# A change to a kernel

A Trainium2 kernel in Tile. Each change is traced through the code before it is run; then its result is given, and at the end why.

## The inputs

From the reference program:

~~~python
D_MODEL = 1024
BATCH = 1
SEQ = 1024
DEPTH = 1
DEC_BATCH = 8
DEC_SEQ = 1
PAST_LEN = 2048
PAGE_SIZE = 128
WINDOW = 128
ATT_BLOCK = 128
HEAD_DIM = 64
N_Q_HEADS = 8
N_KV_HEADS = 2
GQA_GROUP = N_Q_HEADS // N_KV_HEADS
ATT_WIDTH = N_Q_HEADS * HEAD_DIM
KV_WIDTH = N_KV_HEADS * HEAD_DIM
N_BUCKETS = 32
MAX_DISTANCE = WINDOW
M_HEADS = 4
M_DV = (D_MODEL // 2) // M_HEADS
M_DK = M_DV // 2
M_WIDTH = M_HEADS * M_DV
M_QK_WIDTH = M_HEADS * M_DK
MLSTM_CHUNK = 64
D_FF = -(-8 * D_MODEL // (3 * 256)) * 256
N_IN = ATT_WIDTH + 2 * KV_WIDTH + 2 * M_QK_WIDTH + 2 * M_WIDTH + 2 * M_HEADS + 2 * D_MODEL
EPS = 1e-6
NEG = -1e30
kernel_name = 'hybrid_swa_sink_mlstm_decoder_step'
_drawn_inputs = setup_inputs
def setup_inputs(seed: int = 0) -> dict:
    key = jax.random.key(seed)
    ks = jax.random.split(key, 24)
    f32 = jnp.float32
    def nrm(k, shape, scale):
        return scale * jax.random.normal(k, shape, f32)
    win_buf = min(WINDOW, PAST_LEN)
    b_if = jnp.stack([nrm(ks[9], (DEPTH, M_HEADS), 0.1),
                      jnp.linspace(3.0, 6.0, M_HEADS)[None, :] + nrm(ks[10], (DEPTH, M_HEADS), 0.1)], axis=1)
    return {
        'x_prompt': nrm(ks[0], (BATCH, SEQ, D_MODEL), 1.0),
        'x_sample': nrm(ks[1], (DEC_BATCH, DEC_SEQ, D_MODEL), 1.0),
        'cache_k_win': nrm(ks[2], (DEPTH, DEC_BATCH, win_buf, N_KV_HEADS, HEAD_DIM), 1.0),
        'cache_v_win': nrm(ks[3], (DEPTH, DEC_BATCH, win_buf, N_KV_HEADS, HEAD_DIM), 1.0),
        'state_mlstm_C': nrm(ks[4], (DEPTH, DEC_BATCH, M_HEADS, M_DV, M_DK), 0.1),
        'state_mlstm_n': nrm(ks[5], (DEPTH, DEC_BATCH, M_HEADS, M_DK), 0.1),
        'state_mlstm_m': nrm(ks[6], (DEPTH, DEC_BATCH, M_HEADS), 1.0),
        'rel_bias': nrm(ks[7], (N_BUCKETS, N_Q_HEADS), 0.1),
        'w_in': nrm(ks[8], (DEPTH, D_MODEL, N_IN), D_MODEL ** -0.5),
        'b_if': b_if,
        'sinks': nrm(ks[11], (DEPTH, N_Q_HEADS), 0.5),
        'g_attn_norm': 1.0 + nrm(ks[12], (DEPTH, D_MODEL), 0.05),
        'g_head': 1.0 + nrm(ks[13], (DEPTH, M_WIDTH), 0.05),
        'w_att_out': nrm(ks[14], (DEPTH, ATT_WIDTH, D_MODEL), ATT_WIDTH ** -0.5),
        'w_mlstm_out': nrm(ks[15], (DEPTH, M_WIDTH, D_MODEL), M_WIDTH ** -0.5),
        'w_out': nrm(ks[16], (DEPTH, D_MODEL, D_MODEL), D_MODEL ** -0.5),
        'g_ffn_norm': 1.0 + nrm(ks[17], (DEPTH, D_MODEL), 0.05),
        'w_gate': nrm(ks[18], (DEPTH, D_MODEL, D_FF), D_MODEL ** -0.5),
        'w_up': nrm(ks[19], (DEPTH, D_MODEL, D_FF), D_MODEL ** -0.5),
        'w_down': nrm(ks[20], (DEPTH, D_FF, D_MODEL), D_FF ** -0.5),
        'g_final': 1.0 + nrm(ks[21], (D_MODEL,), 0.05),
    }
def setup_inputs(seed=0):
    import zlib
    import numpy as np
    out = dict(_drawn_inputs(seed))
    spreads = {}
    factors = {'rel_bias': 7.089, 'sinks': 8.0, 'g_head': 3.493}
    for name, (base, spread) in spreads.items():
        noise = np.random.default_rng([zlib.crc32(name.encode()), seed]).standard_normal(out[name].shape)
        drawn = base * np.exp(spread * noise) if base else spread * noise
        out[name] = __import__('jax').numpy.asarray(drawn.astype(out[name].dtype))
    for name, factor in factors.items():
        out[name] = (out[name] * factor).astype(out[name].dtype)
    return out
~~~

## The kernel

This version passes the check below. Parts that the changes do not touch are left out, as marked.

~~~python
import math
from contextlib import ExitStack
import numpy as np
import concourse.bass as bass
import concourse.tile as tile
from concourse import mybir
from concourse._compat import with_exitstack
F32 = mybir.dt.float32
F32R = mybir.dt.float32r
BF16 = mybir.dt.bfloat16
AF = mybir.ActivationFunctionType
ALU = mybir.AluOpType
AX = mybir.AxisListType
PSUM = bass.MemoryType.PSUM
DRAM = bass.MemoryType.DRAM
P = 128
D = 1024
NP = 1024
NS = 8
NT = NP + NS
CW = 344
NCH = 3
CHUNKS = (0, 344), (344, 688), (688, 1032)
KD = D // P
NB = NP // P
DFF = 2816
NEG = -1e30
EPS = 1e-6
PARTS = [5, 5, 5, 5, 2]
FIRST = 4
MS = (11, 2, 5)
AS = (6, 4, 2, 1, 2, 1)
ROWS = 8
PER_M = 4.85
Z_OFF = [0, 1, 2, 2, 3, 4, 0]
LAST = (4, 5)
WARM = (17, 3, 3, 4)
START = 4
PER_A = 2.7
AHEAD = 1
LEAD = 1
A_OFF = [0, 2, 3]
EVERY = (2, 2)
ET = mybir.EngineType
IN_ORDER = (ET.PE, ET.SP, ET.Pool)
C_Q, C_K, C_V, C_MQ, C_MK, C_MV, C_O, C_I, C_GA, C_GM = (
    0, 512, 640, 768, 1024, 1280, 1792, 2304, 2312, 3336)
def _bucket(dist):
    n = np.maximum(dist, 0)
    nf = np.maximum(n, 1).astype(np.float32)
    big = 16 + (np.log(nf / np.float32(16)) / np.float32(math.log(8.0)) * np.float32(16)).astype(np.int32)
    return np.where(n < 16, n, np.minimum(big, 31))
def _shape_constants():
    c0 = np.zeros((P, 512), np.float32)
    i = np.arange(P)
    c0[:, 0:128] = np.eye(P, dtype=np.float32)
    c0[:, 128:256] = np.where(i[None, :] >= i[:, None], 0.0, NEG)
    c0[:, 256:384] = 1.0
    c0[:, 384:512] = (i[None, :] // 4 == i[:, None] // 4)
    c1 = np.zeros((33, 512), np.float32)
    x = np.arange(384)
    dist = 255 - x
    ok = (dist >= 0) & (dist < P)
    c1[_bucket(dist)[ok], x[ok]] = 1.0
    c1[32, 0:384][~ok] = NEG
    ds = np.where(i == 0, 0, P - i)
    c1[_bucket(ds), 384 + i] = 1.0
    return c0, c1
@with_exitstack
def decoder_step(ctx, tc, x_prompt, x_sample, cache_k, cache_v, st_c, st_n, st_m, rel_bias, w_in, b_if, sinks,
                 g_attn, g_head, w_att, w_ml, w_out, g_ffn, w_gate, w_up, w_down, g_final, c0, c1,
                 y_prompt, y_sample, p_kw, p_vw, p_c, p_n, p_m, s_kw, s_vw, s_c, s_n, s_m):
    nc = tc.nc
    pe, act, dve, pool, sp = nc.tensor, nc.scalar, nc.vector, nc.gpsimd, nc.sync
    kp = ctx.enter_context(tc.tile_pool(name="kp", bufs=1))
    up = ctx.enter_context(tc.tile_pool(name="up", bufs=20))
    hp = ctx.enter_context(tc.tile_pool(name="hp", bufs=4))
    tp = ctx.enter_context(tc.tile_pool(name="tp", bufs=11))
    wp = ctx.enter_context(tc.tile_pool(name="wp", bufs=2))
    mp = ctx.enter_context(tc.tile_pool(name="mp", bufs=2))
    pg = ctx.enter_context(tc.tile_pool(name="pg", bufs=3, space=PSUM))
    pa = ctx.enter_context(tc.tile_pool(name="pa", bufs=3, space=PSUM))
    pt = ctx.enter_context(tc.tile_pool(name="pt", bufs=2, space=PSUM))
    dp = ctx.enter_context(tc.tile_pool(name="dp", bufs=1, space=DRAM))
    def U(name, dt=F32, shape=None):
        return up.tile(shape or [P, NT], dt, tag="u", name=name)
    def T(name, shape, dt=F32):
        return tp.tile(shape, dt, tag="t", name=name)
    def S(name, shape, bufs=None):
        return mp.tile(shape, F32, tag="s_" + name, name=name, **({"bufs": bufs} if bufs else {}))
    def ps_g(name):
        return pg.tile([P, 512], F32, tag="g", name=name)
    def ps_a(name):
        return pa.tile([P, 512], F32, tag="a", name=name)
    def ps_t(name):
        return pt.tile([P, 512], F32, tag="t", name=name)
    def tt(eng, out, a, b, op):
        return eng.tensor_tensor(out=out, in0=a, in1=b, op=op)
    x_tok = [x_prompt[0, t * P:(t + 1) * P, :] for t in range(NB)] + [x_sample.rearrange("b s d -> (b s) d")]
    rows = [P] * NB + [NS]
    xs = []
    cst = kp.tile([P, 512], F32, name="cst")
    graw = kp.tile([12, P], F32, name="graw")
    ident, maskT, ones, grp4 = (cst[:, i * 128:(i + 1) * 128] for i in range(4))
    nhalf = kp.tile([P, 4], F32, name="nhalf")
    dve.memset(nhalf, -0.5)
    warm = kp.tile([P, 1], F32, name="warm")
    dve.memset(warm, 0.0)
    act.dma_start(cst[:, 0:P], c0[:, 0:P])
    act.activation(warm, warm, AF.Exp)
    gbc = U("gbc", shape=[P, D])
    act.dma_start(gbc, g_attn[0].partition_broadcast(P))
    wz = kp.tile([P, 512], BF16, name="wz")
    dve.memset(wz, 0.0)
    wps = ps_g("warm")
    def keep_warm(n):
        for _ in range(n):
            pe.matmul(wps, wz[:, 0:P], wz, start=True, stop=True)
    keep_warm(WARM[0])
    def x_load(t):
        xt = U(f"x{t}", shape=[P, D])
        sp.dma_start(xt[0:rows[t], :], x_tok[t])
        xs.append(xt)
    class Slice:
        def __init__(self, name, nk, srcs, width=P):
            self.name, self.nk, self.srcs, self.width = name, nk, srcs, width
        def view(self, t):
            return t[:, 0:self.nk * self.width].rearrange("p (k c) -> p k c", c=self.width)
        own = False
        def load(self):
            self.st = U("ws_" + self.name, shape=[P, 8 * P]) if self.own else wp.tile([P, 8 * P], F32, tag="ws", name="ws_" + self.name)
            for dst, src in self.srcs:
                sp.dma_start(dst(self.view(self.st)), src)
        def parts(self):
            if self.own:
                return [U(n + self.name, F32R, [P, 8 * P]) for n in ("wh_", "wl_")]
            return [wp.tile([P, 8 * P], F32R, tag=n, name=n + "_" + self.name) for n in ("wh", "wl")]
        def split(self):
            hi, lo = self.parts()
            n = self.nk * self.width
            m = 1 if n < 1024 else 2
            for i in range(m):
                ns = slice(i * n // m, (i + 1) * n // m)
                split(hi[:, ns], lo[:, ns], self.st[:, ns])
            self.w = self.view(hi), self.view(lo)
    whole = lambda t: t
    def wcols(w, r0, nk, c, name, width=P):
        return Slice(name, nk, [(whole, w[r0:r0 + nk * P, c:c + width].rearrange("(k p) c -> p k c", p=P))], width=width)
    def gemm(ps, w, rhs, cs, tick=None):
        n = len(rhs)
        o = ps[:, 0:cs.stop - cs.start]
        for k in range(n):
            hh, hl = rhs[k]
            if len(w) == 1:
                passes = [(w[0], hl), (w[0], hh)]
            else:
                passes = [(w[1], hh), (w[0], hl), (w[0], hh)]
            for i, (a, b) in enumerate(passes):
                pe.matmul(o, a[:, k, :], b[:, cs], start=(k == 0 and i == 0), stop=(k == n - 1 and i == len(passes) - 1))
            if tick:
                tick()
    def split(hi, lo, src):
        act.activation(hi, src, AF.Copy)
        tt(dve, lo, src, hi.bitcast(F32), ALU.subtract)
    wi = w_in[0]
    def head_slice(base, name):
        return wcols(wi, 0, KD, base, name)
    def q_slice(i):
        def src(kv):
            a = C_Q + kv * 256 + i * 64
            return wi[:, a:a + 64].rearrange("(k p) c -> p k c", p=P)
        return Slice(f"q{i}", KD, [(lambda t: t[:, :, 0:64], src(0)), (lambda t: t[:, :, 64:128], src(1))])
    class GateSlice(Slice):
        def __init__(self):
            Slice.__init__(self, "if", KD, [(whole, wi[:, C_I:C_I + 8].rearrange("(k p) c -> p k c", p=P))], width=8)
        def split(self):
            big, hi = self.parts()
            pool.memset(big.bitcast(F32), 0.0)
            split(hi[:, 0:64], hi[:, 64:128], self.st[:, 0:64])
            big = big.rearrange("p (k c) -> p k c", c=P)
            for q in range(4):
                dve.tensor_copy(big[:, :, 32 * q:32 * q + 4],
                                hi[:, 64 * (q // 2):64 * (q // 2) + 64].rearrange("p (k c) -> p k c", c=8)[:, :, 4 * (q % 2):4 * (q % 2) + 4].bitcast(F32))
            self.w = (big,)
    def att_slice(j):
        def src(kv):
            return w_att[0][kv * 256:kv * 256 + 256, j * P:(j + 1) * P].rearrange("(i d) c -> d i c", d=64)
        return Slice(f"wa{j}", 4, [(lambda t: t[0:64], src(0)), (lambda t: t[64:128], src(1))])
    class Side:
        def __init__(self):
            self.gens = []
        def add(self, *g):
            self.gens.extend(g)
        def step(self, n):
            while n > 0 and self.gens:
                try:
                    next(self.gens[0])
                    n -= 1
                except StopIteration:
                    self.gens.pop(0)
        def drain(self):
            self.step(1 << 30)
    side = Side()
    mark = []
    line = set()
    def main_line(f, *a):
        n = len(nc.cur_bb.bb.instructions)
        f(*a)
        line.update(range(n, len(nc.cur_bb.bb.instructions)))
    class Tile:
        def __init__(self, prods, evac, per=0.0, before=None, pre=None):
            self.prods, self.evac, self.per, self.before, self.pre = prods, evac, per, before, pre
    def run(tiles, jobs, tail):
        sl = [p[0] for t in tiles for p in t.prods] + tail
        queue = [w for w in sl if not w.own]
        for t in range(4):
            x_load(t)
        for i in range(FIRST):
            sl[i].load()
            x_load(4 + i)
        x_load(8)
        loads, splits = queue[2:], queue[2:]
        norm_a(0)
        norm_a(1)
        norm_b(0)
        v0 = norm_t(0)
        keep_warm(WARM[1])
        norm_b(1)
        v1 = norm_t(1)
        keep_warm(WARM[2])
        norm_a(2)
        norm_c(0, v0)
        norm_b(2)
        v2 = norm_t(2)
        keep_warm(WARM[3])
        norm_c(1, v1)
        sl[0].split()
        norm_c(2, v2)
        sl[1].split()
        loads.pop(0).load()
        loads.pop(0).load()
        side.add(skewed([(t,) for t in range(3, NB + 1)], [norm_a, norm_b, norm_t, norm_c], [0, 1, 2, 3]), small_loads())
        acc = [0.0]
        last = {}
        for n, (t, c) in enumerate(jobs):
            last[t] = n
        started = set()
        for n, (t, c) in enumerate(jobs):
            tile_ = tiles[t]
            if t not in started:
                started.add(t)
                if tile_.before:
                    tile_.before()
            if tile_.pre:
                tile_.pre(c)
            rate = tile_.per / sum(len(rhs) for _, rhs in tile_.prods)
            def tick():
                acc[0] += rate
                if acc[0] >= 1.0 - 1e-9:
                    acc[0] -= 1.0
                    side.step(1)
            pss = []
            for i, (w, rhs) in enumerate(tile_.prods):
                ps = ps_g(f"{w.name}_{c}")
                gemm(ps, w.w, rhs, slice(*CHUNKS[c]), tick)
                pss.append(ps)
                done = t == len(tiles) - 1 and i + 1 == len(tile_.prods)
                if done:
                    main_line(tile_.evac, c, *pss)
                if last[t] == n and splits and not w.own:
                    main_line(splits.pop(0).split)
                    if loads:
                        loads.pop(0).load()
            if not done:
                main_line(tile_.evac, c, *pss)
            if n + 2 < FIRST:
                sl[n + 2].split()
            if n + 1 == START:
                mark.append(len(nc.cur_bb.bb.instructions))
    def call(f, *a):
        f(*a)
        yield
    def rstd(v):
        dve.tensor_scalar(v, v, 1.0 / D, EPS, op0=ALU.mult, op1=ALU.add)
        tt(pool, v, v, nhalf[0:v.shape[0], 0:v.shape[1]], ALU.pow)
    hhw = [hp.tile([P, 4, NT], F32R, tag="h", name=f"hh{g}") for g in range(2)]
    hlw = [hp.tile([P, 4, NT], F32R, tag="h", name=f"hl{g}") for g in range(2)]
    h = [(hhw[k // 4][:, k % 4, :], hlw[k // 4][:, k % 4, :]) for k in range(KD)]
    tiles, jobs, tail = [], [], []
    def norm_a(t):
        n = rows[t]
        ss = S("xss", [P, 1], 4)
        jk = T(f"xq{t}", [P, D], BF16)
        act.activation(jk[0:n, :], xs[t][0:n, :], AF.Square, accum_out=ss[0:n, :])
        rstd(ss[0:n, :])
        xs[t] = (xs[t], ss)
    def norm_b(t, _=None):
        n = rows[t]
        xt, ss = xs[t]
        dve.scalar_tensor_tensor(out=xt[0:n, :], in0=xt[0:n, :], scalar=ss[0:n, 0:1], in1=gbc[0:n, :], op0=ALU.mult, op1=ALU.mult)
    def norm_t(t, _=None):
        n = rows[t]
        xt = xs[t][0]
        vs = []
        for g in range(2):
            tps = (ps_t if t % 2 else ps_a)(f"xT{t}_{g}")
            v = tps.rearrange("p (k t) -> p k t", k=4)[:, :, 0:n]
            for j in range(4):
                pe.transpose(v[:, j], xt[0:n, (4 * g + j) * P:(4 * g + j + 1) * P], ident[0:n, 0:n])
            vs.append(v)
        return vs
    def norm_c(t, vs):
        ts_ = slice(t * P, t * P + rows[t])
        for g in range(2):
            split(hhw[g][:, :, ts_], hlw[g][:, :, ts_], vs[g])
    gcol = kp.tile([P, 12], F32, name="gcol")
    def gcol_job():
        gps = ps_t("gps")
        pe.transpose(gps[:, 0:12], graw, ident[0:12, 0:12])
        dve.tensor_copy(gcol, gps[:, 0:12])
        yield
    gb = kp.tile([P, 1], F32, name="gb")
    pool.dma_start(gb[64:68, :], b_if[0, 0, :].rearrange("(h o) -> h o", o=1))
    pool.dma_start(gb[96:100, :], b_if[0, 1, :].rearrange("(h o) -> h o", o=1))
    ra, rb_, rc, rd_, re_, rw = (U("row" + n) for n in "abcdew")
    igr, lfr, rst, br, mr = ra, rb_, rc, rd_, re_
    def if_evac(c, ps):
        cs = slice(*CHUNKS[c])
        n = cs.stop - cs.start
        t = T(f"ifb{c}", [P, n])
        act.activation(t[0:4, :], ps[64:68, 0:n], AF.Identity, bias=gb[64:68, :])
        act.activation(t[32:36, :], ps[96:100, 0:n], AF.Identity, bias=gb[96:100, :])
        tt(dve, igr[0:4, cs], ps[0:4, 0:n], t[0:4, :], ALU.add)
        tt(dve, ra[32:36, cs], ps[32:36, 0:n], t[32:36, :], ALU.add)
    mq = [U(f"mq{j}") for j in range(2)]
    mk = [U(f"mk{j}") for j in range(2)]
    mv = [U(f"mv{j}") for j in range(4)]
    def gate_rows():
        q4 = slice(32, 36)
        z, e, w1, l1 = ra, rb_, rc, rd_
        act.activation(e[q4, :], z[q4, :], AF.Abs)
        act.activation(e[q4, :], e[q4, :], AF.Exp, scale=-1.0)
        dve.tensor_scalar(w1[q4, :], e[q4, :], 1.0, None, op0=ALU.add)
        act.activation(l1[q4, :], w1[q4, :], AF.Ln)
        dve.scalar_tensor_tensor(out=e[q4, :], in0=w1[q4, :], scalar=-1.0, in1=e[q4, :], op0=ALU.add, op1=ALU.subtract)
        act.activation(w1[q4, :], l1[q4, :], AF.Exp, scale=-1.0)
        tt(dve, e[q4, :], e[q4, :], w1[q4, :], ALU.mult)
        tt(dve, l1[q4, :], l1[q4, :], e[q4, :], ALU.subtract)
        dve.scalar_tensor_tensor(out=lfr[0:4, :], in0=z[q4, :], scalar=0.0, in1=l1[q4, :], op0=ALU.min, op1=ALU.subtract)
        h4 = slice(0, 4)
        dve.tensor_tensor_scan(br[h4, 0:NP], rst[h4, 0:NP], lfr[h4, 0:NP], 0.0, op0=ALU.mult, op1=ALU.add)
        dve.tensor_tensor_scan(mr[h4, 0:NP], lfr[h4, 0:NP], igr[h4, 0:NP], 0.0, op0=ALU.add, op1=ALU.max)
        sp.dma_start(p_m[0, 0, :].rearrange("(h o) -> h o", o=1), mr[h4, NP - 1:NP])
        mprev = kp.tile([4, 8], F32, name="mprev")
        dve.memset(mprev[:, 0:1], 0.0)
        ch = lambda t: t[h4, 0:NP].rearrange("p (c t) -> p c t", t=P)
        bm = rst
        dve.tensor_copy(mprev[:, 1:8].unsqueeze(2), ch(mr)[:, 0:7, P - 1:P])
        tt(dve, bm[h4, 0:NP], br[h4, 0:NP], mr[h4, 0:NP], ALU.subtract)
        tt(dve, rw[h4, 0:NP], igr[h4, 0:NP], br[h4, 0:NP], ALU.subtract)
        bme = kp.tile([4, 8], F32, name="bme")
        dve.tensor_copy(bme.unsqueeze(2), ch(bm)[:, :, P - 1:P])
        bc = lambda t: t.unsqueeze(2).to_broadcast([4, 8, P])
        ex = br
        tt(dve, ch(ex), ch(rw), bc(bme), ALU.add)
        act.activation(rw[32:36, 0:NP], ex[h4, 0:NP], AF.Exp)
        act.activation(rw[96:100, 0:NP], mr[h4, 0:NP], AF.Exp, scale=-1.0)
        ex2 = mr
        tt(dve, ch(ex2), ch(bm), bc(mprev), ALU.add)
        act.activation(rw[64:68, 0:NP], ex2[h4, 0:NP], AF.Exp)
        dec = kp.tile([4, 8], F32, name="dec")
        tt(dve, dec, mprev, bme, ALU.add)
        act.activation(dec, dec, AF.Exp)
        d_bm = dp.tile([4, NP], F32, name="d_bm")
        d_dec = dp.tile([4, 8], F32, name="d_dec")
        pool.dma_start(d_bm, bm[h4, 0:NP])
        pool.dma_start(d_dec, dec)
        d_int = dp.tile([4, NP], F32, name="d_int")
        pool.dma_start(d_int, rw[64:68, 0:NP])
        decc = kp.tile([P, 2, 8], F32, name="decc")
        for j in range(2):
            for u in range(2):
                pool.dma_start(decc[64 * u:64 * u + 64, j, :], d_dec[2 * j + u:2 * j + u + 1, :].to_broadcast([64, 8]))
        yield
        cols = kp.tile([P, NB, 4, 4], F32, name="cols")
        for g in range(2):
            ps = ps_t(f"mc{g}")
            for j in range(4):
                pe.transpose(ps[:, j * P:(j + 1) * P], rw[:, (4 * g + j) * P:(4 * g + j + 1) * P], ident)
            for j in range(4):
                dve.tensor_copy(cols[:, 4 * g + j], ps[:, j * P:(j + 1) * P].rearrange("p (q r) -> p q r", r=32)[:, :, 0:4])
        ps3 = ps_t("sp3")
        pe.transpose(ps3[0:NS, 0:4], igr[0:4, NP:NT], ident[0:4, 0:4])
        pe.transpose(ps3[0:NS, 4:8], lfr[0:4, NP:NT], ident[0:4, 0:4])
        gs = kp.tile([NS, 8], F32, name="gs")
        act.copy(gs, ps3[0:NS, 0:8])
        yield d_bm, decc, cols, gs, d_int
    hm = [U(f"hm{j}") for j in range(4)]
    cst_c = [kp.tile([P, P + 1], F32, name=f"cst{j}") for j in range(2)]
    ahead = {}
    def mlstm_z(c):
        if c in ahead:
            return ahead.pop(c)
        t0 = slice(c * P, (c + 1) * P)
        bmb = T(f"bmb{c}", [P, 4, P])
        sp.dma_start(bmb, rows_out[0][:, t0].partition_broadcast(P))
        kq = T(f"kq{c}", [P, 4, P])
        if c > 0:
            iv = rows_out[4].rearrange("(j u) t -> u j t", u=2)[:, :, t0]
            for u in range(2):
                sp.dma_start(kq[64 * u:64 * u + 64, 2:4, :], iv[u].unsqueeze(0).to_broadcast([64, 2, P]))
        return bmb, kq
    def mlstm_w(c, st):
        bmb, kq = st
        t0 = slice(c * P, (c + 1) * P)
        col = rows_out[2][:, c]
        main_line(tt, dve, bmb, bmb, maskT.unsqueeze(1).to_broadcast([P, 4, P]), ALU.add)
        for hd in range(4):
            act.activation(bmb[:, hd, :], bmb[:, hd, :], AF.Exp, bias=col[:, 0, hd:hd + 1])
        if c > 0:
            for j in range(2):
                main_line(tt, dve, kq[:, 2 + j, :], kq[:, 2 + j, :], mq[j][:, t0], ALU.mult)
        return bmb, kq, col
# ... lines 424 to 458 left out
    def mlstm_u(c, st):
# ... lines 460 to 465 left out
        for j in range(2):
            ups = ps[:, j * 129:(j + 1) * 129]
            if c == 0:
                dve.tensor_copy(cst_c[j], ups)
            else:
                dve.scalar_tensor_tensor(out=cst_c[j], in0=cst_c[j], scalar=rows_out[1][:, j, c:c + 1], in1=ups,
                                         op0=ALU.mult, op1=ALU.add)
        return num, col
    def mlstm_c(c, st):
# ... lines 475 to 480 left out
        jk = mp.tile([P, P], BF16, tag="s_jk", name=f"mj{c}")
# ... lines 482 to 489 left out
    def mlstm_d(c, num):
        t0 = slice(c * P, (c + 1) * P)
        hps = ps_t(f"mh{c}")
        for hd in range(4):
            pe.transpose(hps[:, hd * P:(hd + 1) * P], num[:, hd, 0:P], ident)
        for hd in range(4):
            act.copy(hm[hd][:, t0], hps[:, hd * P:(hd + 1) * P])
    def mlstm_state_out():
        for j in range(2):
            ps = ps_t(f"co{j}")
            pe.transpose(ps[:, 0:P], cst_c[j][:, 0:P], ident)
            o = T("co", [P, P])
            act.copy(o, ps[:, 0:P])
            sp.dma_start(p_c[0, 0, 2 * j:2 * j + 2].rearrange("h v d -> v h d"), o.rearrange("p (h d) -> p h d", d=64))
            sp.dma_start(p_n[0, 0, 2 * j:2 * j + 2].rearrange("h (d o) -> (h d) o", o=1), cst_c[j][:, P:P + 1])
    def mlstm_sample():
# ... lines 506 to 517 left out
        dq = dp.tile([NS, 4, 64], F32, name="dq")
        dk = dp.tile([NS, 4, 64], F32, name="dk")
        dv = dp.tile([NS, 512], F32, name="dv")
        dg = dp.tile([2, NS, 4], F32, name="dg")
# ... lines 522 to 542 left out
        cs = [cc, cc2]
# ... lines 544 to 588 left out
        dh = dp.tile([P, 32], F32, name="dh")
# ... lines 590 to 602 left out
    sink = kp.tile([P, 8], F32, name="sink")
    nsink = kp.tile([P, 8], F32, name="nsink")
    sinks_s = kp.tile([64, 1], F32, name="sinks_s")
    bias_s = kp.tile([64, P], F32, name="bias_s")
    rb = kp.tile([33, 8], F32, name="rb")
# ... lines 608 to 610 left out
    def small_loads():
# ... lines 612 to 615 left out
        pool.dma_start(oh, c1)
        rows_in.append(oh)
        pool.memset(rb[32:33, :], 1.0)
        pool.dma_start(rb[0:32, :], rel_bias)
# ... lines 620 to 627 left out
    def bias_tables():
        oh = rows_in[0]
        rb8 = kp.tile([32, 8, 8], F32, name="rb8")
# ... lines 631 to 636 left out
        d_t = dp.tile([8, 384], F32, name="d_t")
        pool.dma_start(d_t, trow)
        d_b = dp.tile([8, P, 385], F32, name="d_b")
# ... lines 640 to 650 left out
    def k_parts():
        ka.extend(U(f"ka{kv}", F32R) for kv in range(2))
        kl.append(U("kl", F32R))
        t = slice(0, NP)
        for kv in range(2):
            src = slice(64 * kv, 64 * kv + 64)
            for o in range(2):
                act.activation(ka[kv][64 * o:64 * o + 64, t], kT[src, t], AF.Copy)
            tt(dve, kl[0][src, t], kT[src, t], ka[kv][src, t].bitcast(F32), ALU.subtract)
# ... lines 660 to 673 left out
    def q_parts(i, bp):
        z = T(f"az{i}_{bp}", [P, 2, 256], F32R)
        for kv in range(2):
            hs, ls = (slice(64 * o, 64 * o + 64) for o in (kv, 1 - kv))
            q = qT[i][hs, 2 * bp * P:(2 * bp + 2) * P]
            act.activation(z[hs, kv], q, AF.Copy)
            tt(dve, z[ls, kv], q, z[hs, kv].bitcast(F32), ALU.subtract)
        zq[i, bp] = z
    def attn_a(i, bp):
# ... lines 683 to 685 left out
        mx = S("amx", [P, 4], 3)
        nks = [P if 2 * bp + u == 0 else 2 * P for u in range(2)]
        spss = [ps_a(f"as{i}_{bp}_{kv}") for kv in range(2)]
        for u in range(2):
# ... lines 690 to 720 left out
    def attn_c(i, bp, st):
        prs, nks = st
        pTs = []
        for u in range(2):
# ... lines 725 to 730 left out
            pT = T(f"apt{i}_{bp}_{u}", [P, 512])
            cp = act.copy if u == 0 else dve.tensor_copy
            if nkb == 2:
                cp(pT, tps)
            else:
                for kv in range(2):
                    cp(pT[:, 256 * kv:256 * kv + P], tps[:, 256 * kv:256 * kv + P])
            pTs.append(pT)
        return pTs, nks
    def attn_d(i, bp, st):
        pTs, nks = st
        yps = ps_a(f"ay{i}_{bp}")
        for u in range(2):
            b, nkb = 2 * bp + u, nks[u] // P
            for kb in range(nkb):
                for kv in range(2):
                    o = 64 * kv
                    c = (2 * kv + kb) * P
                    pe.matmul(yps[o:o + 64, u * P:(u + 1) * P], vtok[:, b + 1 - nkb + kb, o:o + 64], pTs[u][:, c:c + P],
                              start=(kb == 0), stop=(kb == nkb - 1))
        act.copy(yat[i][:, 2 * bp * P:(2 * bp + 2) * P], yps[:, 0:256])
    def skewed(units, stages, offs):
        st = {}
        for t in range(len(units) + max(offs)):
            for o, f in zip(offs, stages):
                if 0 <= t - o < len(units):
                    u = units[t - o]
                    st[u] = f(*u, st[u]) if u in st else f(*u)
                    yield
    def among(main, sub, every):
        n = 0
        for _ in main:
            n += 1
            if n % every == 0:
                next(sub, None)
            yield
        yield from sub
    def attn_sample():
        sc = slice(NP, NT)
        ks = U("ks", shape=[P, NS, P])
        vs = U("vs", shape=[P, NS, P])
        sp.dma_start(ks[1:P, :, :], cache_k[0, :, 1:P].rearrange("b j k d -> j b (k d)"))
        sp.dma_start(vs[1:P, :, :], cache_v[0, :, 1:P].rearrange("b j k d -> j b (k d)"))
        ps = ps_t("snew")
        pe.transpose(ps[0:NS, 0:P], kT[:, sc], ident)
        pe.transpose(ps[0:NS, P:2 * P], vT[:, sc], ident)
        new = T("snewt", [NS, 2 * P])
        act.copy(new, ps[0:NS, 0:2 * P])
        pool.dma_start(ks[0:1, :, :], new[:, 0:P])
        pool.dma_start(vs[0:1, :, :], new[:, P:2 * P])
        for dst, src, o in ((s_kw, cache_k, 0), (s_vw, cache_v, P)):
            pool.dma_start(dst[0, :, 0:P - 1], src[0, :, 1:P])
            pool.dma_start(dst[0, :, P - 1].rearrange("b k d -> b (k d)"), new[:, o:o + P])
        for _ in range(AS[0]):
            yield
        kst = U("kst", shape=[P, NS, P])
        for g in range(2):
            ps = ps_t(f"kst{g}")
            for j in range(4):
                pe.transpose(ps[:, j * P:(j + 1) * P], ks[:, 4 * g + j, :], ident)
            act.copy(kst[:, 4 * g:4 * g + 4, :], ps.rearrange("p (b d) -> p b d", d=P))
        for _ in range(AS[1]):
            yield
        qb = S("qb", [P, NS, 8], 1)
        pool.memset(qb, 0.0)
        for i in range(4):
            pool.tensor_copy(qb[0:64, :, i], qT[i][0:64, sc])
            pool.tensor_copy(qb[64:128, :, 4 + i], qT[i][64:128, sc])
        for _ in range(AS[2]):
            yield
        ps = ps_t("ssT")
        for b in range(NS):
            pe.matmul(ps[:, 8 * b:8 * b + 8], kst[:, b, :], qb[:, b, :], start=True, stop=True)
        sT = S("sT", [P, 64], 1)
        act.copy(sT, ps[:, 0:64])
        for _ in range(AS[3]):
            yield
        ps = ps_t("ss")
        pe.transpose(ps[0:64, 0:P], sT, ident)
        pr = S("spr", [64, P], 1)
        c = S("sc4", [64, 4], 1)
        dve.tensor_tensor_reduce(out=pr, in0=ps[0:64, 0:P], in1=bias_s, scale=1.0, scalar=NEG, op0=ALU.add, op1=ALU.max,
                                 accum_out=c[:, 0:1])
        tt(dve, c[:, 0:1], c[:, 0:1], sinks_s, ALU.max)
        tt(dve, c[:, 2:3], sinks_s, c[:, 0:1], ALU.subtract)
        dve.tensor_scalar(c[:, 0:1], c[:, 0:1], -1.0, None, op0=ALU.mult)
        act.activation(pr, pr, AF.Exp, bias=c[:, 0:1], accum_out=c[:, 1:2])
        act.activation(c[:, 2:3], c[:, 2:3], AF.Exp)
        tt(dve, c[:, 1:2], c[:, 1:2], c[:, 2:3], ALU.add)
        dve.reciprocal(out=c[:, 1:2], in_=c[:, 1:2])
        dve.tensor_scalar(pr, pr, c[:, 1:2], None, op0=ALU.mult)
        for _ in range(AS[4]):
            yield
        ps = ps_t("spt")
        pe.transpose(ps[:, 0:64], pr, ident[0:64, 0:64])
        pT = S("spT", [P, 64], 1)
        act.copy(pT, ps[:, 0:64])
        for _ in range(AS[5]):
            yield
        ps = ps_t("spv")
        for b in range(NS):
            pe.matmul(ps[:, 8 * b:8 * b + 8], vs[:, b, :], pT[:, 8 * b:8 * b + 8], start=True, stop=True)
        pv = ps[:, 0:64].rearrange("p (b h) -> p h b", h=8)
        for i in range(4):
            dve.tensor_copy(yat[i][0:64, sc], pv[0:64, i, :])
            dve.tensor_copy(yat[i][64:128, sc], pv[64:128, 4 + i, :])
    def w1(base, name):
        return wcols(wi, 0, KD, base, name)
    def plain(sl, dst, scale, per, before=None):
        def evac(c, ps):
            a, b = CHUNKS[c]
            act.activation(dst[:, a:b], ps[:, 0:b - a], AF.Copy, scale=scale)
        tiles.append(Tile([(sl, h)], evac, per, before))
    rows_out = []
    def rows_job():
        g = gate_rows()
        next(g)
        for _ in range(ROWS):
            yield
        main_line(lambda: rows_out.extend(next(g)))
        for c in range(AHEAD):
            ahead[c] = mlstm_z(c)
        yield
    tiles.append(Tile([(GateSlice(), h)], if_evac, 5))
    plain(w1(C_MQ, "mq0"), mq[0], 1.0, 5)
    plain(w1(C_MQ + P, "mq1"), mq[1], 1.0, 5)
    plain(w1(C_MK, "mk0"), mk[0], 0.125, 5)
    plain(w1(C_MK + P, "mk1"), mk[1], 0.125, 1.5, lambda: side.add(gcol_job(), bias_tables(), rows_job()))
    for j in range(4):
        plain(w1(C_MV + j * P, f"mv{j}"), mv[j], 1.0, 1)
    def mlstm_start():
        main = skewed([(c,) for c in range(NB)], [mlstm_z, mlstm_a, mlstm_b, mlstm_u, mlstm_c, mlstm_d, mlstm_w], Z_OFF)
        side.add(among(main, mlstm_sample(), EVERY[0]), call(mlstm_state_out), call(k_parts), *[call(q_parts, 0, n) for n in range(LEAD)])
    def attn_start():
        side.drain()
        v_tokens()
        main = skewed([(i, bp) for i in range(4) for bp in range(4)], [attn_a, attn_c, attn_d], A_OFF)
        side.add(among(main, attn_sample(), EVERY[1]))
    plain(w1(C_K, "k"), kT, 1.0, PER_M, mlstm_start)
    plain(w1(C_V, "v"), vT, 1.0, PER_M)
    for i in range(4):
        plain(q_slice(i), qT[i], 0.125, PER_M if i < 2 else PER_A, attn_start if i == 2 else None)
    zo = [None] * 4
    def head_gate(j, cs):
        dve.scalar_tensor_tensor(out=hm[j][:, cs], in0=hm[j][:, cs], scalar=gcol[:, 8 + j:9 + j], in1=zo[j][:, cs], op0=ALU.mult, op1=ALU.mult)
    def o_tile(j):
        def before():
            zo[j] = U(f"zo{j}")
        def evac(c, ps):
            cs = slice(c * CW, (c + 1) * CW)
            z = zo[j][:, cs]
            if c == 0:
                act.activation(z, ps[:, 0:CW], AF.Exp, scale=-1.0)
                dve.tensor_scalar(z, z, 1.0, None, op0=ALU.add)
                dve.reciprocal(out=z, in_=z)
                head_gate(j, cs)
            else:
                act.copy(z, ps[:, 0:CW])
        return Tile([(w1(C_O + j * P, f"o{j}"), h)], evac, PER_A, before)
    tiles.extend(o_tile(j) for j in range(4))
    ym, ya, mixm, mixed = [], [], [None] * KD, []
    def pair_split(dst, src, gate=False):
        def pre(c):
            if c == 0:
                dst.extend((U(f"{src[0].name[:2]}h{j}", F32R), U(f"{src[0].name[:2]}l{j}", F32R)) for j in range(4))
            cs = slice(c * CW, (c + 1) * CW)
            for j in range(4):
                if gate and c:
                    main_line(lambda: act.activation(zo[j][:, cs], zo[j][:, cs], AF.Sigmoid))
                    head_gate(j, cs)
                split(dst[j][0][:, cs], dst[j][1][:, cs], src[j][:, cs])
        return pre
    def gm_tile(j):
        def before():
            mixm[j] = U(f"mixm{j}")
            if j == 0:
                side.drain()
        def evac(c, ps, ps2):
            cs = slice(c * CW, (c + 1) * CW)
            sg = S("sg1", [P, CW], 2)
            act.activation(sg, ps[:, 0:CW], AF.Sigmoid)
            tt(dve, mixm[j][:, cs], ps2[:, 0:CW], sg, ALU.mult)
        return Tile([(w1(C_GM + j * P, f"gm{j}"), h), (wcols(w_ml[0], 0, 4, j * P, f"wm{j}"), ym)], evac, 0, before, pair_split(ym, hm, True) if j == 0 else None)
    tiles.extend(gm_tile(j) for j in range(KD))
    def mix_split(j, c):
        cs = slice(c * CW, (c + 1) * CW)
        split(mixed[j][0][:, cs], mixed[j][1][:, cs], mixm[j][:, cs])
    def ga_tile(j):
        def before():
            if j == KD - 1:
                xr_load(0)
                xr_load(1)
        def evac(c, ps, ps2):
            cs = slice(c * CW, (c + 1) * CW)
            sg = S("sg1", [P, CW], 2)
            act.activation(sg, ps[:, 0:CW], AF.Sigmoid)
            tt(dve, sg, ps2[:, 0:CW], sg, ALU.mult)
            tt(dve, mixm[j][:, cs], mixm[j][:, cs], sg, ALU.add)
        return Tile([(w1(C_GA + j * P, f"ga{j}"), h), (att_slice(j), ya)], evac, 0, before, pair_split(ya, yat) if j == 0 else None)
    tiles.extend(ga_tile(j) for j in range(KD))
    x1 = [None] * KD
    xr = {}
    def xr_load(q):
        cols_ = slice(q * 256, (q + 1) * 256)
        for i in range(0, NB, 2):
            t = T(f"xr{i}_{q}", [P, 2, 256])
            sp.dma_start(t, x_prompt[0, i * P:(i + 2) * P, cols_].rearrange("(u p) d -> p u d", p=P))
            xr[q, i], xr[q, i + 1] = t[:, 0], t[:, 1]
        t = T(f"xr{NB}_{q}", [P, 256])
        sp.dma_start(t[0:NS, :], x_tok[NB][:, cols_])
        xr[q, NB] = t
    def residual():
        n_ = 0
        for k in range(KD):
            x1[k] = U(f"x1_{k}")
            q, o = k // 2, k % 2 * P
            for grp in ([0, 1, 2], [3, 4, 5], [6, 7, 8]):
                a = grp[0] * P
                wid = sum(rows[t] for t in grp)
                tps = (ps_a, ps_t)[n_ % 2](f"xr{grp[0]}_{k}")
                n_ += 1
                for j, t in enumerate(grp):
                    n = rows[t]
                    pe.transpose(tps[:, j * P:j * P + n], xr[q, t][0:n, o:o + P], ident[0:n, 0:n])
                act.copy(x1[k][:, a:a + wid], tps[:, 0:wid])
                if k in (1, 3) and grp[0] == 6:
# ... lines 957 to 961 left out
    def ffn_split(j, c):
        cs = slice(c * CW, (c + 1) * CW)
        g = gcol[:, j:j + 1]
        act.activation(f[j][0][:, cs], x1[j][:, cs], AF.Copy, scale=g)
        dve.scalar_tensor_tensor(out=f[j][1][:, cs], in0=x1[j][:, cs], scalar=g, in1=f[j][0][:, cs].bitcast(F32),
                                 op0=ALU.mult, op1=ALU.subtract)
    def wo_start():
        g = [[hp.tile([P, 4, NT], F32R, tag="h", name=f"m{n}{i}") for i in range(2)] for n in "hl"]
        mixed.extend((g[0][k // 4][:, k % 4, :], g[1][k // 4][:, k % 4, :]) for k in range(KD))
        side.add(residual())
    def wo_tile(j):
        def before():
            if j == 0:
                wo_start()
                ssq[0] = U("ssq")
        def evac(c, ps):
            cs = slice(c * CW, (c + 1) * CW)
            tt(dve, x1[j][:, cs], ps[:, 0:CW], x1[j][:, cs], ALU.add)
            if j == 0:
                act.activation(ssq[0][:, cs], x1[j][:, cs], AF.Square)
            else:
                sg = S("sg1", [P, CW], 2)
                act.activation(sg, x1[j][:, cs], AF.Square)
                tt(dve, ssq[0][:, cs], ssq[0][:, cs], sg, ALU.add)
        def pre(c):
            for k in range(KD):
                mix_split(k, c)
            if c == 0:
                side.step(2)
        return Tile([(wcols(w_out[0], 0, KD, j * P, f"wo{j}"), mixed)], evac, 1, before, pre if j == 0 else None)
    tiles.extend(wo_tile(j) for j in range(KD))
    def ffn_start():
        side.drain()
        g = [[hp.tile([P, 4, NT], F32R, tag="h", name=f"f{n}{i}") for i in range(2)] for n in "hl"]
        f.extend((g[0][k // 4][:, k % 4, :], g[1][k // 4][:, k % 4, :]) for k in range(KD))
    def rr_job(c):
# ... lines 998 to 1003 left out
        for i, (o, n) in enumerate(blocks):
            pe.matmul(ps[0:n, i:i + 1], ssq[0][:, o:o + n], ones[:, 0:1], start=True, stop=True)
        m = len(blocks) - 1
        n = blocks[m][1]
        for sl, q in ((slice(0, m), P), (slice(m, m + 1), n)):
# ... lines 1009 to 1019 left out
    def up_tile(m, ac):
        def before():
            if m == 0:
                ffn_start()
                side.add(*[rr_job(c) for c in range(NCH)])
            ac.append((U(f"ah{m}", F32R), U(f"al{m}", F32R)))
        def pre(c):
            for j in range(KD):
                ffn_split(j, c)
        def evac(c, ps, ps2):
            ah, al = ac[-1]
            cs = slice(c * CW, (c + 1) * CW)
            z = S("sg1", [P, CW], 2)
            tt(dve, z, ps[:, 0:CW], rr[0][:, cs], ALU.mult)
            act.activation(z, z, AF.Silu)
            u = S("sg2", [P, CW], 2)
            tt(dve, u, ps2[:, 0:CW], rr[0][:, cs], ALU.mult)
            tt(dve, u, u, z, ALU.mult)
            split(ah[:, cs], al[:, cs], u)
        return Tile([(wcols(w_gate[0], 0, KD, m * P, f"wg{m}"), f), (wcols(w_up[0], 0, KD, m * P, f"wu{m}"), f)], evac, 3 if m == 0 else 1, before, pre if m == 0 else None)
    def down_tile(m0, nm, j, ac):
        def evac(c, ps):
            cs = slice(c * CW, (c + 1) * CW)
            tt(dve, x1[j][:, cs], ps[:, 0:CW], x1[j][:, cs], ALU.add)
        return Tile([(wcols(w_down[0], m0 * P, nm, j * P, f"wd{m0}_{j}"), ac)], evac)
    m0 = 0
    for nm in PARTS:
        ac = []
        tiles.extend(up_tile(m, ac) for m in range(m0, m0 + nm))
        if m0 + nm < DFF // P:
            tiles.extend(down_tile(m0, nm, j, ac) for j in range(KD))
            m0 += nm
    tail.extend(wcols(w_down[0], m0 * P, PARTS[-1], g * 512, f"wl{g}", 512) for g in range(2))
    jobs.extend((t, c) for c in range(NCH) for t in range(FIRST))
    jobs.extend((t, c) for t in range(FIRST, len(tiles)) for c in range(NCH))
    for t in tiles[2:FIRST]:
        t.prods[0][0].own = True
    run(tiles, jobs, tail)
    gf = U("gf", shape=[P, D])
    sp.dma_start(gf, g_final.partition_broadcast(P))
    y_tok = [y_prompt[0, t * P:(t + 1) * P, :] for t in range(NB)] + [y_sample.rearrange("b s d -> (b s) d")]
    fin = {}
    def fin_half(t, g):
        n = rows[t]
        if g == 0:
            fin[t] = U(f"yo{t}", shape=[P, D]), S("fss", [P, 3], 3), [], len(fin)
        ot, ss, pss, pos = fin[t]
        ps = (ps_a, ps_t)[pos % 2](f"yt{t}_{g}")
        for j in range(4):
            k = 4 * g + j
            pe.transpose(ps[0:n, j * P:(j + 1) * P], x1[k][:, t * P:t * P + n], ident)
        act.activation(ot[0:n, g * 512:(g + 1) * 512], ps[0:n, :], AF.Square, accum_out=ss[0:n, g:g + 1])
        pss.append(ps)
    def fin_stat(t):
        n = rows[t]
        ss = fin[t][1]
        tt(dve, ss[0:n, 2:3], ss[0:n, 0:1], ss[0:n, 1:2], ALU.add)
        rstd(ss[0:n, 2:3])
    def fin_out(t):
        n = rows[t]
        ot, ss, pss, pos = fin[t]
        dve.scalar_tensor_tensor(out=ot[0:n, 0:512], in0=pss[0][0:n, :], scalar=ss[0:n, 2:3], in1=gf[0:n, 0:512],
                                 op0=ALU.mult, op1=ALU.mult)
        act.activation(ot[0:n, 512:D], pss[1][0:n, :], AF.Copy, scale=ss[0:n, 2:3])
        tt(pool, ot[0:n, 512:D], ot[0:n, 512:D], gf[0:n, 512:D], ALU.mult)
        sp.dma_start(y_tok[t], ot[0:n, :])
    def fin_gain(t, g):
        n = rows[t]
        ot, ss, pss, pos = fin[t]
        gs = slice(g * 512, (g + 1) * 512)
        tt(dve, ot[0:n, gs], pss[g][0:n, :], gf[0:n, gs], ALU.mult)
    def fin_last(t):
        n = rows[t]
        ot, ss, pss, pos = fin[t]
        dst = y_tok[t].rearrange("t (g d) -> g t d", g=2)
        dve.tensor_scalar(ot[0:n, 0:512], ot[0:n, 0:512], ss[0:n, 2:3], None, op0=ALU.mult)
        act.activation(ot[0:n, 512:D], ot[0:n, 512:D], AF.Copy, scale=ss[0:n, 2:3])
        sp.dma_start(dst[0], ot[0:n, 0:512])
        act.dma_start(dst[1], ot[0:n, 512:D])
    late = []
    def fin_late():
        if late:
            fin_out(late.pop())
    def finish(toks):
        for t in toks:
            fin_half(t, 0)
            yield
            fin_half(t, 1)
            fin_stat(t)
            fin_late()
            late.append(t)
            yield
    def fl_job(j, a, wid):
        cs = slice(a, a + wid)
        hi, lo = tail[j // 4].w
        js = slice((j % 4) * P, (j % 4 + 1) * P)
        ps = ps_g(f"fl{j}_{a}")
        gemm(ps, (hi[:, :, js], lo[:, :, js]), ac, cs)
        tt(dve, x1[j][:, cs], ps[:, 0:wid], x1[j][:, cs], ALU.add)
    def fl_tail():
        for a, wid, toks in ((0, 512, (0, 1, 2, 3)), (768, 264, (8, 6, 7)), (512, 256, LAST)):
            for j in range(KD):
# ... lines 1122 to 1124 left out
                elif a == 512 and j > 5:
                    fin_half(toks[j - 6], 0)
                else:
                    side.step(1)
            if a != 512:
# ... lines 1130 to 1132 left out
    def last_rows(t, u):
        fin_gain(t, 0)
        fin_half(t, 1)
        fin_half(u, 1)
        fin_gain(t, 1)
        fin_stat(t)
        fin_gain(u, 0)
        fin_stat(u)
        fin_last(t)
        fin_gain(u, 1)
        fin_last(u)
# ... lines 1144 to 1146 left out
    for n, i in enumerate(nc.cur_bb.bb.instructions):
        if i.engine in IN_ORDER or n < mark[0] or n in line:
            if i.engine in order:
                tc.add_manual_dep(i, order[i.engine].name, mybir.DependencyInfo(mybir.DependencyClass.NoSync, mybir.DependencyReason.DATA),
                                  reason="program order")
            order[i.engine] = i
_INS = ['x_prompt', 'x_sample', 'cache_k_win', 'cache_v_win', 'state_mlstm_C', 'state_mlstm_n', 'state_mlstm_m',
        'rel_bias', 'w_in', 'b_if', 'sinks', 'g_attn_norm', 'g_head', 'w_att_out', 'w_mlstm_out', 'w_out',
        'g_ffn_norm', 'w_gate', 'w_up', 'w_down', 'g_final', 'c0', 'c1']
_OUTS = [((1, 1024, 1024), 'float32'), ((8, 1, 1024), 'float32'),
# ... lines 1157 to 1160 left out
def kernel(**inputs):
# ... lines 1162 to 1170 left out
    for name in _INS:
        a = _np.ascontiguousarray(inputs[name])
        arrays[f"in_{name}_dram"] = a
        args.append(nc.dram_tensor(f"in_{name}_dram", a.shape, _mybir.dt.from_np(a.dtype), kind="ExternalInput").ap())
    for i, (shape, dtype) in enumerate(_OUTS):
        dt = _mybir.dt.from_np(_np.dtype(dtype))
        args.append(nc.dram_tensor(f"out_{i}_dram", shape, dt, kind="ExternalOutput").ap())
    with _tile.TileContext(nc) as tc:
        decoder_step(tc, *args)
    r = _run(nc, [arrays], core_ids=[0])
    return tuple(r.results[0][f"out_{i}_dram"] for i in range(len(_OUTS)))
~~~

## The check

Each version is built for the chip and then run in the instruction-level simulator with its race detector on. The run must end, and the outputs must be finite and agree with the reference within bounds. A version can fail by a data race, a semaphore race, a deadlock, NaN or inf, wrong values, a read of memory that it has not written, or a refusal by the build. The simulator fills memory that was never written with NaN and refuses most reads of bytes that still belong to an earlier tile. Tile gives a tile its slot at its first write; tiles of one tag take their slots in the order in which the code first writes them, while other ready work may be reordered; a deadlock over slots is found when the kernel is built.

## Change 1, to the kernel above

~~~diff
--- before.py
+++ after.py
@@ -38,6 +38,7 @@
 START = 4
 PER_A = 2.7
 AHEAD = 1
+CUT = 512
 LEAD = 1
 A_OFF = [0, 2, 3]
 EVERY = (2, 2)
@@ -149,12 +150,15 @@
     def gemm(ps, w, rhs, cs, tick=None):
         n = len(rhs)
         o = ps[:, 0:cs.stop - cs.start]
+        if len(w) == 1:
+            for i in range(2 * n):
+                pe.matmul(o, w[0][:, i % n, :], rhs[i % n][i // n][:, cs], start=(i == 0), stop=(i == 2 * n - 1))
+                if i % 2:
+                    tick()
+            return
         for k in range(n):
             hh, hl = rhs[k]
-            if len(w) == 1:
-                passes = [(w[0], hl), (w[0], hh)]
-            else:
-                passes = [(w[1], hh), (w[0], hl), (w[0], hh)]
+            passes = [(w[1], hh), (w[0], hl), (w[0], hh)]
             for i, (a, b) in enumerate(passes):
                 pe.matmul(o, a[:, k, :], b[:, cs], start=(k == 0 and i == 0), stop=(k == n - 1 and i == len(passes) - 1))
             if tick:
@@ -179,7 +183,7 @@
             split(hi[:, 0:64], hi[:, 64:128], self.st[:, 0:64])
             big = big.rearrange("p (k c) -> p k c", c=P)
             for q in range(4):
-                dve.tensor_copy(big[:, :, 32 * q:32 * q + 4],
+                pool.tensor_copy(big[:, :, 32 * q:32 * q + 4],
                                 hi[:, 64 * (q // 2):64 * (q // 2) + 64].rearrange("p (k c) -> p k c", c=8)[:, :, 4 * (q % 2):4 * (q % 2) + 4].bitcast(F32))
             self.w = (big,)
     def att_slice(j):
@@ -297,7 +301,9 @@
     def norm_b(t, _=None):
         n = rows[t]
         xt, ss = xs[t]
-        dve.scalar_tensor_tensor(out=xt[0:n, :], in0=xt[0:n, :], scalar=ss[0:n, 0:1], in1=gbc[0:n, :], op0=ALU.mult, op1=ALU.mult)
+        for eng, g in ((dve, slice(0, CUT)), (pool, slice(CUT, D))):
+            if g.start < g.stop:
+                eng.scalar_tensor_tensor(out=xt[0:n, g], in0=xt[0:n, g], scalar=ss[0:n, 0:1], in1=gbc[0:n, g], op0=ALU.mult, op1=ALU.mult)
     def norm_t(t, _=None):
         n = rows[t]
         xt = xs[t][0]
@@ -851,7 +857,7 @@
         for c in range(AHEAD):
             ahead[c] = mlstm_z(c)
         yield
-    tiles.append(Tile([(GateSlice(), h)], if_evac, 5))
+    tiles.append(Tile([(GateSlice(), h)], if_evac, 2))
     plain(w1(C_MQ, "mq0"), mq[0], 1.0, 5)
     plain(w1(C_MQ + P, "mq1"), mq[1], 1.0, 5)
     plain(w1(C_MK, "mk0"), mk[0], 0.125, 5)
~~~

### Trace

1. The diff, hunk by hunk.
 - A new constant `CUT = 512`.
 - `gemm`: when `len(w) == 1`, a loop of 2n matmuls into the same `o` replaces the paired passes, with a tick on odd `i`.
 - `gemm`: the remaining path keeps its three passes for two-part weights.
 - `GateSlice.split`: four copies into `big` move from `dve` to `pool` (tags "wh", "wl", SBUF).
 - `norm_b`: one instruction over 1024 columns becomes a `dve` half (0:512) and a `pool` half (512:1024), in place on `xt`.
 - The gate tile's `per` goes from 5 to 2, which alters how many side steps run while its matmuls are traced. No tag, `bufs` or shape changes.

2. `CUT`. It is used only in `norm_b`. Both slices are non-empty (0:512 and 512:1024), so together they cover all of D once.

3. The `gemm` indices. Only `GateSlice` sets a one-element `self.w = (big,)`; `fl_job` passes a pair. So n = 8.
 - i=0 takes `w[0][:, 0, :]` with `rhs[0][0]`, which is hh of k=0, with start true.
 - i=7 takes k=7, hh; i=8 takes k=0, hl; i=15 takes k=7, hl, with stop true.
 - All 16 products are present. One start at i=0 clears the bank's bits for the quadrants written. The output is M=128 and at most 344 columns, inside one 2 KiB bank.
 - Can `tick` be None here? The one caller for the gate tile is `run`, which passes `tick`. Ticks fall at i=1,3,...,15, eight in all, which equals the count assumed by `rate`. The arithmetic is sound apart from when the ticks come.

4. The gate copies on `pool`. `hi` and `lo` are SBUF tiles from `wp`; `hi[:, 0:64]` is written by `act`, and `hi[:, 64:128]` by the `dve` subtract.
 - The copies read them after those writes in trace order, so Tile makes the waits.
 - `pool.memset(big...)` precedes the copies on the same engine. Each Q7 core serves its own 16 partitions in both, so no core reads or overwrites what another core wrote.
 - No operand is in PSUM, which GpSimd cannot reach. The destination column groups 32q:32q+4 are unchanged.

5. The `norm_b` halves. `xt`, `ss` and `gbc` are SBUF. `ss` is written by `rstd`, whose `pow` is on `pool` with the same partitions.
 - The halves touch disjoint columns, and `norm_t` reads all of them afterwards, so both are waited on.
 - Does GpSimd accept `scalar_tensor_tensor`? The Trainium skill does not say; the operands break no rule printed for that engine. This remains a small unknown of the build.
 - The in-place write names the same elements as its first input.

6. The new `per` of 2. The side line does real work: `side.add(skewed([(t,) for t in range(3, NB + 1)], [norm_a, norm_b, norm_t, norm_c], [0, 1, 2, 3]), small_loads())`. Question: is each token block's `norm_c` traced before the matmuls that read its columns of `h`?
 - Units are t=3..8, six of them. The outer trips yield 1, 2, 3, 4, 4, 4, 3, 2, 1 steps, 24 in total.
 - `norm_c` comes last within a trip while it is active. So `norm_c(3)` is step 10, `norm_c(4)` step 14, `norm_c(5)` step 18, `norm_c(6)` step 21, `norm_c(7)` step 23 and `norm_c(8)` step 24.
 - Steps 15 to 18 are `norm_a(8)`, `norm_b(7)`, `norm_t(6)`, `norm_c(5)`.

7. Steps available. `jobs` starts with c=0 for tiles 0..3, then c=1 for tiles 0..3, then c=2.
 - Chunk 0 is columns 0..343, covered by blocks 0..2, which are done before the loop.
 - Chunk 1 is columns 344..687. Block 5 holds columns 640..767, so chunk 1 needs `norm_c(5)`, step 18.
 - Before the change: four jobs at 5 steps give 20, so step 18 was traced before the job (0, 1).
 - After: job (0, 0) has rate 2/8 = 0.25, steps at ticks 4 and 8, leaving `acc` 0. Jobs (1, 0), (2, 0) and (3, 0) have rate 0.625 and steps at ticks 2, 4, 5, 7 and 8, five each. The total is 2 + 15 = 17.

8. Does anything else advance the side line earlier? `side.step` elsewhere is in `wo_tile.pre`, `fl_tail`, and `side.drain()` in later starts. Tiles 0..3 have neither `before` nor `pre`. `sl[n + 2].split()` and `mark.append` do not step it. So 17 stands, one short.

9. The job (0, 1). Its rate is 0.25, so its first side step comes at tick 4, after i=7.
 - Matmuls i=0..7 read `rhs[k][0][:, 344:688]`, hh for all eight k, and are traced before `norm_c(5)` writes `hhw[g][:, :, 640:768]`.
 - Tile takes dependencies from trace order. The `norm_c(5)` write therefore becomes a write after those reads, and cannot supply them; the `IN_ORDER` edges for the PE do not alter this.
 - The `hhw` tiles are the first users of their `hp` slots, and columns 640..687 have no other writer. Those 48 columns hold fill. The i=8..15 matmuls read hl after step 18, which is too late for hh.
 - The read is certain on every schedule, and its NaN would accumulate into columns 296..343 of the gate PSUM tile and then into `igr` and `ra`.

10. Chunk 2 for completeness. Job (0, 1) raises the total to 19, and jobs (1..3, 1) to 34, against 24 needed; blocks 6 to 8 are in time. The other tiles of chunk 1 come after step 18 and are also in time.

11. Weighing. The matmul and copy rewrites and the engine split hold; `scalar_tensor_tensor` on GpSimd leaves a small build doubt. The lowered `per` leaves `norm_c(5)` one step late, and the first eight matmuls of the gate tile's chunk 1 read 48 columns per k that nobody has written. That read comes before any NaN can appear downstream, so the forecast is a failure by reading unwritten memory, with a report as NaN the nearest alternative.

Verdict before the run: it reads memory that it has not written, or goes out of bounds (chance of passing: 3 in 100).

### Result

The version was refused by the build.

~~~text
ValueError: I-195: Engine Pool is invalid for TensorScalarPtr instruction. Must be DVE. A scalar_tensor_tensor runs only on the Vector engine (DVE), and the compiler refuses the program. Use nc.vector.scalar_tensor_tensor
  line 1185, in kernel: decoder_step(tc, *args)
  line 1063, in decoder_step: run(tiles, jobs, tail)
  line 229, in run: norm_b(0)
  line 306, in norm_b: eng.scalar_tensor_tensor(out=xt[0:n, g], in0=xt[0:n, g], scalar=ss[0:n, 0:1], in1=gbc[0:n, g], op0=ALU.mult, op1=ALU.mult)
~~~

## Trying a fix

The message refuses a `scalar_tensor_tensor` on Pool: the first call, `norm_b(0)` in `run`, reaches the `(pool, slice(CUT, D))` turn of the change's loop. That form must run on DVE. A repair can give Pool the same product in a form it accepts; returning the half to `dve` would undo the split. The kernel already runs `tt(pool, ...)` in `rstd` and `fin_out`, so two such products serve, the statistic broadcast along the columns. Behind this waits the fault of trace steps 6 to 9: `per` 2 gives 2 + 15 = 17 side steps before job (0, 1), while `norm_c(5)` is step 18. A `per` of 3 gives 3 + 15 = 18, the least whole value that suffices.

~~~diff
--- before.py
+++ after.py
@@ -302,7 +302,8 @@
         n = rows[t]
         xt, ss = xs[t]
-        for eng, g in ((dve, slice(0, CUT)), (pool, slice(CUT, D))):
-            if g.start < g.stop:
-                eng.scalar_tensor_tensor(out=xt[0:n, g], in0=xt[0:n, g], scalar=ss[0:n, 0:1], in1=gbc[0:n, g], op0=ALU.mult, op1=ALU.mult)
+        a, b = slice(0, CUT), slice(CUT, D)
+        dve.scalar_tensor_tensor(out=xt[0:n, a], in0=xt[0:n, a], scalar=ss[0:n, 0:1], in1=gbc[0:n, a], op0=ALU.mult, op1=ALU.mult)
+        tt(pool, xt[0:n, b], xt[0:n, b], ss[0:n, 0:1].to_broadcast([n, D - CUT]), ALU.mult)
+        tt(pool, xt[0:n, b], xt[0:n, b], gbc[0:n, b], ALU.mult)
     def norm_t(t, _=None):
         n = rows[t]
@@ -858,5 +859,5 @@
             ahead[c] = mlstm_z(c)
         yield
-    tiles.append(Tile([(GateSlice(), h)], if_evac, 2))
+    tiles.append(Tile([(GateSlice(), h)], if_evac, 3))
     plain(w1(C_MQ, "mq0"), mq[0], 1.0, 5)
     plain(w1(C_MQ + P, "mq1"), mq[1], 1.0, 5)
~~~

Pool now gets only tensor-by-tensor products, in the same order of multiplication, on disjoint columns and the same partitions. At `per` 3 the gate job steps at ticks 3, 6 and 8, so step 18 falls on the last tick of job (3, 0), just before job (0, 1), with `acc` back at 0. Remaining risks are the broadcast operand on Pool, the Pool copies into an F32R tile, which the build had not reached, and left-out side work. A pass is likely. Chance of passing: 85 in 100.

The patched version passed the check.

The pass confirms that the build accepts the broadcast product and the Pool copies, and that the check finds no fault; the patched version was not run on a chip. The patch cures the refusal and keeps the column split. It gives up the single Pool instruction for two and the change's `per` of 2 for 3. The raised `per` rests on the count, since no run tested it alone.

## Why change 1 failed

What decides is which engine accepts an instruction: the message ties `scalar_tensor_tensor` to the Vector engine, whatever the operands. Before the change `norm_b` named `dve` outright. A second fault, which the build never reached, turns on the rule that a write must be traced before the reads it is to supply, or Tile makes it wait for them. The earlier `per` of 5 gave 20 side steps before job (0, 1), two more than `norm_c(5)` needs.

On a chip. The build refuses this version, so no program exists and nothing reaches a chip.

The trace in hindsight. Step 5 asked the deciding question, "Does GpSimd accept `scalar_tensor_tensor`?", and left it as "a small unknown of the build". Step 11 then ranked it below a fault that only a run could meet, although the build comes first. The printed code gave a strong hint: every other printed `scalar_tensor_tensor` is on `dve`, and `fin_out` does one half that way while the other half is an `act` scaling followed by a pool `tt` multiply.

The count in steps 6 to 9 stands when redone, but the unwritten read it predicts was never run: the build stopped the failing version first, and the patched version has `per` 3. Calling the read the first failure was wrong. Step 11's statement that the engine split holds was also false as the change wrote it, since the pool half of `norm_b` is the instruction refused; the patched version shows that a split by columns can stand with another instruction. Step 4 misnames the gate tiles: in `GateSlice.split` the two parts are `big` and `hi`, and there is no `lo`; this does not alter its conclusion.

To carry over. When a change moves part of an instruction to another engine, check first that the engine accepts that instruction, and weigh an unanswered question of this kind before faults that need a built program, since a refusal comes before them. Here `scalar_tensor_tensor` is refused on Pool, while the printed pool work of the kernel uses `tensor_tensor`, `tensor_copy`, `memset` and DMA.
